# A change to a kernel

A Trainium2 kernel in raw Bass. Each change is traced through the code before it is run; then its result is given, and at the end why.

## The inputs

From the reference program:

~~~python
D_MODEL = 1024
BATCH = 1
SEQ = 256
DEPTH = 2
N_MIXERS = 2
N_A_LAYERS = (DEPTH + N_MIXERS - 1) // N_MIXERS
N_B_LAYERS = DEPTH // N_MIXERS
ATTN_HEAD_DIM = 128
ATTN_HEADS = D_MODEL // ATTN_HEAD_DIM
MOBA_BLOCK = 256
MOBA_TOPK = 3
Q_CHUNK = 128
ROPE_THETA = 10000.0
SSM_EXPAND = 2
SSM_D_INNER = SSM_EXPAND * D_MODEL
SSM_HEAD_DIM = 64
SSM_HEADS = SSM_D_INNER // SSM_HEAD_DIM
SSM_GROUPS = 8
SSM_HEADS_PER_GROUP = SSM_HEADS // SSM_GROUPS
SSM_STATE = 128
SSM_CONV = 4
SSM_CHUNK = 128
SSM_CONV_DIM = SSM_D_INNER + 2 * SSM_GROUPS * SSM_STATE
SSM_IN_DIM = SSM_D_INNER + SSM_CONV_DIM + SSM_HEADS
D_FF = 2816
EPS = 1e-6
DEPTH_2 = 1
HG_HEADS = 8
HG_DK = 128
HG_DV = D_MODEL // HG_HEADS
HG_CHUNK = 64
RET_HEADS = 8
RET_DV = D_MODEL // RET_HEADS
RET_DK = RET_DV // 2
RET_CHUNK = 128
ROPE_BASE = 10000.0
HG_Q = HG_HEADS * HG_DK
HG_V = HG_HEADS * HG_DV
RET_Q = RET_HEADS * RET_DK
RET_V = RET_HEADS * RET_DV
D_IN = sum(SPLITS)
_drawn_inputs = setup_inputs
def setup_inputs(seed=0):
    out = dict(first_inputs(seed))
    for name, value in second_inputs(seed + 1).items():
        if name != "x":
            out[name + "_2"] = value
    return out
def setup_inputs(seed=0):
    import zlib
    import numpy as np
    out = dict(_drawn_inputs(seed))
    spreads = {}
    factors = {'attn_q_norm': 4.641,
     'attn_k_norm': 5.414,
     'ssm_conv_b': 3.041,
     'norm_g_2': 6.492,
     'b_ada_2': 6.115,
     'hg_lb_logits_2': 8.0,
     'hg_norm_g_2': 8.0,
     'ret_norm_g_2': 8.0}
    for name, (base, spread) in spreads.items():
        noise = np.random.default_rng([zlib.crc32(name.encode()), seed]).standard_normal(out[name].shape)
        drawn = base * np.exp(spread * noise) if base else spread * noise
        out[name] = __import__('jax').numpy.asarray(drawn.astype(out[name].dtype))
    for name, factor in factors.items():
        out[name] = (out[name] * factor).astype(out[name].dtype)
    return out
~~~

## The kernel

This version passes the check below. Parts that the changes do not touch are left out, as marked.

~~~python
from contextlib import ExitStack
import numpy as np
import concourse.bass as bass
from concourse import mybir
F32 = mybir.dt.float32
R32 = mybir.dt.float32r
I32 = mybir.dt.int32
U32 = mybir.dt.uint32
ALU = mybir.AluOpType
ACT = mybir.ActivationFunctionType
X_AXIS = mybir.AxisListType.X
P = 128
SEQ = 256
TT = SEQ // P
D = 1024
KD = D // P
# ... lines 17 to 31 left out
CONVD = DI + 2 * NB
# ... lines 33 to 105 left out
def build(nc, w, out):
    with ExitStack() as ctx:
        sems = {}
        def sem(name):
            if name not in sems:
                sems[name] = ctx.enter_context(nc.semaphore(name))
            return sems[name]
# ... lines 113 to 165 left out
        psum = ctx.enter_context(nc.psum_tensor("psum", [P, 8, 512], F32))
# ... lines 167 to 298 left out
        def split_hi(act, unit, step=0, per=0):
# ... lines 300 to 305 left out
            act.activation(w_hi[:, slot, :], raw[:, slot, :], ACT.Copy).then_inc(sem("hi_ready"), 1)
# ... lines 307 to 331 left out
        def linear_unit(pe, unit, k0, tiles, a_hi, a_lo, banks, ready=None):
            hi, lo = use_unit(pe, unit)
            for kk in range(4):
                k = k0 + kk
                if ready:
                    pe.wait_ge(sem(ready[0]), ready[1] + k + 1)
                for t in range(TT):
                    to = psum[:, banks[t], :]
                    a, b = a_hi[:, k, t * P:(t + 1) * P], a_lo[:, k, t * P:(t + 1) * P]
                    pe.matmul(to, a, hi[:, kk, :], start=k == 0, stop=False)
                    pe.matmul(to, a, lo[:, kk, :], start=False, stop=False)
                    m = pe.matmul(to, b, hi[:, kk, :], start=False, stop=k == tiles - 1)
            m.then_inc(sem("unit_used"), 1)
        def linear_chunk(pe, unit, k0s, a_hi, a_lo, banks, ready=None):
            for j, k0 in enumerate(k0s):
                linear_unit(pe, unit + j, k0, k0s[-1] + 4, a_hi, a_lo, banks, ready)
        def turned_chunk(pe, unit, banks, ready=None, between=None):
            for j in range(2):
                hi, lo = use_unit(pe, unit + j)
                for kk in range(4):
                    k = 4 * j + kk
                    if ready:
                        pe.wait_ge(sem(ready[0]), ready[1] + k + 1)
                    for c in range(4):
                        to = psum[:, banks[c // 2], (c % 2) * SEQ:(c % 2 + 1) * SEQ]
                        a, b = hi[:, kk, c * P:(c + 1) * P], lo[:, kk, c * P:(c + 1) * P]
# ... lines 358 to 378 left out
        def norm_act(act, n, gain, deferred, late_unit=UNITS):
            if not deferred:
                squares(act, n)
                act.wait_ge(sem("rstd"), n + 1)
                for cs in HALVES:
                    act.activation(xn[:, 1, cs], x[:, 1, cs], ACT.Copy, scale=rstd[:, 1:2]).then_inc(sem("xn_1"), 1)
# ... lines 385 to 389 left out
        def hT_hi_tiles(act, n, gain, ks):
            for k in ks:
                act.wait_ge(sem("xT"), KD * n + (k | 1) + 1)
                act.activation(hT_hi[:, k, :], turned_x(n, k), ACT.Copy, scale=col(gain[0], gain[1] + k))\
# ... lines 394 to 434 left out
        def norm_pe(pe, n, deferred, xn_before=0):
            for k in range(KD):
                for t in range(TT):
                    if k % 4 == 0:
                        if not deferred:
                            pe.wait_ge(sem(f"xn_{t}"), xn_before + k // 4 + 1)
                        elif n:
# ... lines 442 to 483 left out
        def ffn_pe(pe, f, n, before_last=None):
            u0, done = FIRST_UNIT[f], NFC * FFNS.index(f)
            def columns(u, banks, step=0, per=0, ready=False, half_way=None):
# ... lines 487 to 489 left out
                hi, lo = (part[:, slot, :].rearrange("p (k n) -> p k n", k=KD) for part in (w_hi, w_lo))
                for k in range(KD):
# ... lines 492 to 495 left out
                    elif u == 0:
# ... lines 497 to 499 left out
                    sides = [(psum[:, banks[i], :].rearrange("p (s n) -> p s n", s=2), i * P) for i in range(2)]
                    for both, at_ in sides:
                        pe.matmul(both, hi[:, k, at_:at_ + P], hT[:, k, :, :], start=k == 0, stop=False, skip_group_check=True)
                    for both, at_ in sides:
                        m = pe.matmul(both[:, 0, :], lo[:, k, at_:at_ + P], hT_hi[:, k, :], start=False,
# ... lines 505 to 517 left out
            def down(u, c, step=0, per=0, first=False):
# ... lines 519 to 521 left out
                hi, lo = (part[:, slot, :].rearrange("p (k n) -> p k n", k=2) for part in (w_hi, w_lo))
                for k in range(2):
                    for t in range(TT):
                        a, b = hidT_hi[:, k, t * P:(t + 1) * P], hidT_lo[:, k, t * P:(t + 1) * P]
                        for h in range(2):
                            to, cs = psum[:, 4 + 2 * t + h, :], slice(512 * h, 512 * h + 512)
                            pe.matmul(to, a, hi[:, k, cs], start=first and k == 0, stop=False)
                            pe.matmul(to, a, lo[:, k, cs], start=False, stop=False)
                            m = pe.matmul(to, b, hi[:, k, cs], start=False, stop=False)
                m.then_inc(sem("unit_used"), 1)
            def last_down(u, c):
                hi, lo = (part[:, u % SLOTS, :].rearrange("p (k n) -> p k n", k=2) for part in (w_hi, w_lo))
                pe.wait_ge(sem("lo_ready"), u + 1)
                pe.wait_ge(sem("ffn_hidT"), done + c + 1)
                for h in range(2):
                    cs = slice(512 * h, 512 * h + 512)
                    for t in range(TT):
                        for k in range(2):
                            to = psum[:, 4 + 2 * t + h, :]
                            a, b = last_hidT_hi[:, k, t * P:(t + 1) * P], last_hidT_lo[:, k, t * P:(t + 1) * P]
                            pe.matmul(to, a, hi[:, k, cs], start=False, stop=False)
                            pe.matmul(to, a, lo[:, k, cs], start=False, stop=False)
                            m = pe.matmul(to, b, hi[:, k, cs], start=False, stop=k == 1)
# ... lines 545 to 561 left out
        def ffn_act(act, f, n):
            u0, done = FIRST_UNIT[f], NFC * FFNS.index(f)
            def gate_part(u, c, step=0, per=0):
# ... lines 565 to 567 left out
                act.activation(silu_g[:, :, :], psum[:, b:b + 2, SEQ:2 * SEQ], ACT.Copy).then_inc(sem("ffn_part"), 1)
            def up_part(u, c, step=0, per=0):
# ... lines 570 to 572 left out
                act.activation(hid[:, :, :], psum[:, b:b + 2, SEQ:2 * SEQ], ACT.Copy).then_inc(sem("ffn_part"), 1)
# ... lines 574 to 576 left out
            def hidden_hi(c, to=hidT_hi):
                act.wait_ge(sem("ffn_hid"), done + c + 1)
                act.activation(to[:, :, :], hid[:, :, :], ACT.Copy).then_inc(sem("ffn_hidT_hi"), 1)
# ... lines 580 to 607 left out
        def ffn_dve(dve, f, before_last=None, with_ada=False):
# ... lines 609 to 627 left out
            def hidden_lo(c, hi=hidT_hi, lo=hidT_lo):
                dve.wait_ge(sem("ffn_hidT_hi"), done + c + 1)
                dve.tensor_tensor(lo[:, :, :], hid[:, :, :], hi[:, :, :].bitcast(F32), ALU.subtract)\
# ... lines 631 to 775 left out
        def start_act(act):
            start_act_loads(act)
            act.wait_ge(sem("const1_in"), 32)
            act.activation(table_use[:, :], ident[:, 0:1], ACT.Copy)
            act.wait_ge(sem("cols"), 1)
            def first_hi(k):
                cs = slice(k * UNIT // 4, (k + 1) * UNIT // 4)
                act.activation(w_hi[:, 0, cs], raw[:, 0, cs], ACT.Copy).then_inc(sem("first_hi" if k < 3 else "hi_ready"), 1)
# ... lines 784 to 879 left out
        def attn_pe(pe):
# ... lines 881 to 891 left out
            def wo_tile(j, k):
                n = BY_ROWS[j][1]
                hi, lo = use_unit(pe, u + j)
                pe.wait_ge(sem("oT"), k + 1)
                for t in range(TT):
                    to = psum[:, pair_banks(n)[t], :]
                    a, b = (o[:, k % 4, t * P:(t + 1) * P] for o in (oT_hi[k // 4], oT_lo[k // 4]))
                    pe.matmul(to, a, hi[:, k % 4, :], start=k == 0, stop=False)
                    pe.matmul(to, a, lo[:, k % 4, :], start=False, stop=False)
                    m = pe.matmul(to, b, hi[:, k % 4, :], start=False, stop=k == HEADS - 1)
# ... lines 902 to 946 left out
        def attn_act(act):
# ... lines 948 to 950 left out
            for i in range(12):
# ... lines 952 to 954 left out
                if i % 2:
# ... lines 956 to 958 left out
                    for t in range(TT):
                        act.activation(to[:, t, :], psum[:, pair_banks(c)[t], :], ACT.Copy, scale=rstd[:, t:t + 1])\
# ... lines 961 to 981 left out
        def head_slot_act(act, slot):
            h = head_in(slot, 3)
            if h is not None:
                act.wait_ge(sem("o_ready"), h + 1)
                act.activation(oT_hi[h // 4][:, h % 4, :], psum[:, 7, 0:SEQ], ACT.Copy).then_inc(sem("oT_hi"), 1)
            h = head_in(slot, 0)
            if h is not None:
# ... lines 989 to 991 left out
                act.activation(qkT[:, h % 2, :, :], psum[:, 4, :].rearrange("p (j n) -> p j n", j=2), ACT.Copy)\
                   .then_inc(sem("qkT"), 1)
            h = head_in(slot, 2)
            if h is not None:
# ... lines 996 to 998 left out
                act.activation(probT[:, h % 2, :], psum[:, 6, 0:3 * P], ACT.Copy).then_inc(sem("probT"), 1)
# ... lines 1000 to 1047 left out
            split_lo(dve, u + 1 + SLOTS)
            for h in range(2):
                dve.wait_ge(sem("unit_used"), u + 3 + h)
                add_half(dve, h, pair_banks(h))
        def qk_norm_dve(dve, c):
            cs = slice(4 * c, 4 * c + 4)
            n0 = QKV_COLUMNS[c]
            dve.wait_ge(sem("qk_sq"), c + 1)
            dve.tensor_reduce(qk_ss[:, :, cs], heads(qk_sq[:, :, :]), X_AXIS, ALU.add).then_inc(sem("qk_ss"), 1)
            dve.wait_ge(sem("qk_ss"), c + 1)
            part = SCALE ** -2 if n0 < D else 1.0
            dve.tensor_scalar(qk_ms[:, :, cs], qk_ss[:, :, cs], part / HD, part * EPS, ALU.mult, ALU.add)\
               .then_inc(sem("qk_ms"), 1)
        def rope_dve(dve, c):
            order = in_order(dve, "vector_order")
            name, both, one, two = roped_chunk(c)
            dve.wait_ge(sem("rope_tables"), 8)
            cos, sin = (rope_c[name, part] for part in ("cos", "sin"))
            order(dve.tensor_tensor(rope_a[:, :, :, :], both, by_head(cos[:, :, :, :].rearrange("p t a d -> p t (a d)")),
                                    ALU.mult),
                  dve.tensor_tensor(rope_b[:, :, :, 0:HALF], two, by_head(sin[:, :, 0, :]), ALU.mult),
                  dve.tensor_tensor(rope_b[:, :, :, HALF:HD], one, by_head(sin[:, :, 1, :]), ALU.mult))
            if name == "q":
                dve.tensor_tensor(both, rope_a[:, :, :, :], rope_b[:, :, :, :], ALU.add).then_inc(sem("roped"), 1)
            else:
                order(dve.tensor_tensor(rope_a[:, :, :, :], rope_a[:, :, :, :], rope_b[:, :, :, :], ALU.add))
                dve.wait_ge(sem("qk_rstd"), c + 1)
                r_ = qk_rstd[:, :, 4 * c:4 * c + 4].unsqueeze(3).broadcast_to([P, TT, 4, HD])
                dve.tensor_tensor(both, rope_a[:, :, :, :], r_, ALU.mult).then_inc(sem("roped"), 1)
        def bias_dve(dve, slot):
            order = in_order(dve, "vector_order")
            h = head_in(slot, 1)
            if h is not None:
                dve.wait_ge(sem("scores"), h + 1)
                diagonal = psum[:, 5, 0:3 * P].rearrange("p (b k) -> p b k", k=P)[:, 0:3:2, :]
                order(dve.tensor_tensor(diagonal, diagonal, c1("causal").unsqueeze(1).broadcast_to([P, 2, P]), ALU.add))
                order(*(dve.tensor_reduce(top_s[:, h, t:t + 1], psum[:, 5, SEEN[t]], X_AXIS, ALU.max)
                        for t in range(TT)))
                dve.wait_ge(sem("qk_rstd"), 1 + 2 * (h // 4))
                dve.scalar_tensor_tensor(bias_s[:, h, :], top_s[:, h, :], -1.0, q_scale(h), ALU.mult, ALU.mult)\
                   .then_inc(sem("bias"), 1)
        def prob_dve(dve, slot):
            order = in_order(dve, "vector_order")
            h = head_in(slot, 3)
            if h is not None:
                dve.wait_ge(sem("oT_hi"), h + 1)
                to, hi = (o[h // 4][:, h % 4, :] for o in (oT_lo, oT_hi))
                dve.tensor_tensor(to, psum[:, 7, 0:SEQ], hi.bitcast(F32), ALU.subtract).then_inc(sem("oT"), 1)
            h = head_in(slot, 1)
            if h is not None:
                dve.wait_ge(sem("exps"), 2 * h + 2)
                order(dve.reciprocal(inv_s[:, h, :], sum_s[:, h, :]))
                for t in range(TT):
                    dve.tensor_scalar(prob[:, h % 2, SEEN[t]], prob[:, h % 2, SEEN[t]], inv_s[:, h, t:t + 1], None,
                                      ALU.mult).then_inc(sem("prob"), 1)
        def add_to_x(dve, stage, units, banks):
            u = FIRST_UNIT[stage]
            for h in range(2):
                for j in range(units - 1):
                    split_lo(dve, u + units * h + j + SLOTS)
                dve.wait_ge(sem("unit_used"), u + units * (h + 1))
                add_half(dve, h, banks[h])
                if h == 0:
                    split_lo(dve, u + units - 1 + SLOTS)
        def add_half(dve, h, banks):
            cs = slice(512 * h, 512 * h + 512)
            for t in range(TT):
                dve.tensor_tensor(x[:, t, cs], psum[:, banks[t], :], x[:, t, cs], ALU.add).then_inc(sem("x_added"), 1)
        CHUNKS = CONVD // 512
        X_CHUNKS = DI // 512
        B_CHUNKS = NB // 512
        ITEMS = GROUPS * TT
        DT_CHUNK = FIRST_UNIT["ssm_dt"] - FIRST_UNIT["ssm_xbc"] >> 1
        SUMS_CHUNK = DT_CHUNK + 1
        def xbc_unit(c):
            if c < DT_CHUNK:
                return FIRST_UNIT["ssm_xbc"] + 2 * c
            return FIRST_UNIT["ssm_xbc_last"] + 2 * (c - DT_CHUNK)
        def cum(i):
            g, t = divmod(i, TT)
# ... lines 1128 to 1133 stand in the diff
            src = w["ssm_w_in"][0].rearrange("(k p) n -> p k n", p=P)[:, :, DI + CONVD:DI + CONVD + SH]
            dst = raw[:, u % SLOTS, 0:KD * SH].rearrange("p (k n) -> p k n", k=KD)
            load_unit(sp, u, [(dst[:, k:k + 4, :], src[:, k:k + 4, :]) for k in (0, 4)])
            load_linear(sp, "ssm_xbc_last", "ssm_w_in", DI + 512 * DT_CHUNK, (0, 4), CHUNKS - DT_CHUNK)
            load_linear(sp, "ssm_z", "ssm_w_in", 0, (0, 4), DI // 512)
            for i, (h, q) in enumerate(OUT_UNITS):
                u = FIRST_UNIT["ssm_out"] + i
                load_unit(sp, u, [(raw_unit(u % SLOTS)[:, k:k + 2, :], src)
                                  for k, src in halves_of("ssm_w_out", 4 * q, 512 * h)])
        def ssm_pe(pe):
            keep_busy(pe, BUSY_BEFORE_XN)
            norm_pe(pe, 4, False)
            def step_sizes():
                use_unit(pe, FIRST_UNIT["ssm_dt"])
                slot = FIRST_UNIT["ssm_dt"] % SLOTS
                to = psum[:, 6, 0:SEQ]
                for k in range(KD):
                    a, b = (part[:, slot, k * SH:k * SH + P] for part in (w_hi, w_lo))
                    pe.matmul(to, a, hT_hi[:, k, :], start=k == 0, stop=False)
                    pe.matmul(to, a, hT_lo[:, k, :], start=False, stop=False)
                    m = pe.matmul(to, b, hT_hi[:, k, :], start=False, stop=k == KD - 1)
                m.then_inc(sem("unit_used"), 1)
            def turn_steps():
                pe.wait_ge(sem("head_rows"), 1)
                for t in range(TT):
                    m = pe.transpose(psum[:, 6, SEQ + t * SH:SEQ + (t + 1) * SH], head_rows[0:SH, t * P:(t + 1) * P],
                                     ident[0:SH, 0:SH])
                m.then_inc(sem("dt_turned"), 1)
            for c in range(CHUNKS):
                if c == DT_CHUNK:
                    step_sizes()
                if c >= 2:
                    pe.wait_ge(sem("conv_out"), 4 * (c - 1))
                b = 2 * (c % 2)
                turned_chunk(pe, xbc_unit(c), (b, b + 1), ("hT", KD * 4) if c == 0 else None,
                             turn_steps if c == DT_CHUNK else None)
                if 1 <= c <= X_CHUNKS:
                    ssm_turn(pe, c - 1)
                if c == SUMS_CHUNK:
                    pe.wait_ge(sem("a_dt"), 1)
                    for t in range(TT):
                        pe.matmul(psum[:, 7, t * SH:(t + 1) * SH], c1("runsum"), per_token["a_dt"][:, t, :],
                                  start=True, stop=True)
                    pe.matmul(psum[:, 7, 2 * SH:3 * SH], ones, per_token["a_dt"][:, 0, :], start=True, stop=True)
                    for t in range(TT):
                        m = pe.matmul(psum[0:SH, 6, t * P:(t + 1) * P], per_token["a_dt"][:, t, :], c1("runsum"),
# ... lines 1180 to 1198 stand in the diff
                if g:
                    pe.wait_ge(sem("within"), 3 * (g - 1) + 2 + t)
                else:
                    pe.wait_ge(sem("rows"), X_CHUNKS)
                pe.wait_ge(sem("xbc"), 4 * (CHUNKS - 1) if g < GROUPS // 2 else 4 * CHUNKS)
                pe.matmul(psum[:, 4 + t, 0:SEQ - t * P], bcT[:, g, t * P:(t + 1) * P], bcT[:, GROUPS + g, t * P:SEQ],
                          start=True, stop=True).then_inc(sem("ssm_scores"), 1)
            def outputs(i):
                g, t = divmod(i, TT)
                pe.wait_ge(sem("within"), 3 * g + 1 + 2 * t)
                pe.wait_ge(sem("xdt"), i + 1)
                if i >= 2:
                    pe.wait_ge(sem("y"), i - 1)
                parts = ([(cross[:, g % 2, :, :], 0)] if t else []) + [(cum(i), t)]
                for hh in range(HPG):
                    for n, (weights, rows) in enumerate(parts):
                        for half in range(2):
                            ts = slice(64 * half, 64 * half + 64)
                            m = pe.matmul(psum[ts, 6 + i % 2, hh * SP:(hh + 1) * SP], weights[:, hh, ts],
                                          xdt[:, rows, hh, :], start=n == 0, stop=n == len(parts) - 1)
# ... lines 1219 to 1225 stand in the diff
                for kk in range(4):
                    k, b = 4 * q + kk, 2 + 2 * (q % 2) + kk // 2
                    for t in range(TT):
                        at_ = (kk % 2) * SEQ + t * P
                        m = pe.transpose(psum[:, b, at_:at_ + P], y[:, t, k * P:(k + 1) * P], ident)
                    m.then_inc(sem("y_turned"), 1)
            for j in range(ITEMS // 2):
                z_unit(j)
                if j == 0:
                    pe.wait_ge(sem("a_sum"), 2)
                    pe.wait_ge(sem("head_rows"), 2)
                scores(2 * j)
                scores(2 * j + 1)
                if j:
                    outputs(2 * j - 2)
                    outputs(2 * j - 1)
                if j == 6:
                    turn_y(0)
            pe.wait_ge(sem("z"), 4)
            for i, (h, q) in enumerate(OUT_UNITS):
                linear_unit(pe, FIRST_UNIT["ssm_out"] + i, 4 * q, KI, yT_hi, yT_lo, OUT_BANKS[h], ("yT", 0))
                if i == 0:
                    outputs(ITEMS - 2)
                    outputs(ITEMS - 1)
                    turn_y(1)
                    pe.wait_ge(sem("y"), ITEMS)
                if i in (2, 3):
                    turn_y(i)
        def ssm_turn(pe, c):
            pe.wait_ge(sem("xbc"), 4 * (c + 1))
            if c:
                pe.wait_ge(sem("rows"), c)
            for i in range(4):
                for t in range(TT):
                    m = pe.transpose(psum[:, 4 + t, i * P:(i + 1) * P], xT[:, c % 2, i, t * P:(t + 1) * P], ident)
            m.then_inc(sem("rows_ready"), 1)
        def ssm_act(act):
            norm_act(act, 4, ("mix_norm", KD), False, FIRST_UNIT["ssm_xbc"] - 1 + SLOTS)
            def copy_rows(c):
                act.wait_ge(sem("rows_ready"), c + 1)
# ... lines 1266 to 1272 stand in the diff
            def cross_exps(g):
                act.wait_ge(sem(f"cum_in_{g // 2 % 2}"), 16 * (g // 4 + 1))
                if g >= 2:
                    act.wait_ge(sem("ssm_out"), TT * (g - 1))
                for hh in range(HPG):
                    act.activation(cross[:, g % 2, hh, :], cum(TT * g + 1)[:, hh, :], ACT.Exp,
                                   bias=per_head["rest"][:, HPG * g + hh:HPG * g + hh + 1]).then_inc(sem("crossed"), 1)
            for c in range(CHUNKS):
                if c == DT_CHUNK:
                    act.wait_ge(sem("unit_used"), FIRST_UNIT["ssm_dt"] + 1)
                    act.wait_ge(sem("rows"), X_CHUNKS)
                    act.activation(head_rows[0:SH, :], psum[0:SH, 6, 0:SEQ], ACT.Copy).then_inc(sem("head_rows"), 1)
                    split_hi(act, FIRST_UNIT["ssm_dt"] + SLOTS)
                    act.wait_ge(sem("per_head_in"), 48)
                    act.activation(per_head["a_rate"][:, :], per_head["a_rate"][:, :], ACT.Exp)\
                       .then_inc(sem("a_rate"), 1)
                u = xbc_unit(c)
                split_hi(act, u + SLOTS)
                if c == CHUNKS - 1:
                    act.wait_ge(sem("a_sum"), 2)
                    cross_exps(0)
                if c == DT_CHUNK:
                    act.wait_ge(sem("dt_abs"), 1)
                    act.activation(per_token["dt_exp"][:, :, :], per_token["dt_a"][:, :, :], ACT.Exp, scale=-1.0)\
                       .then_inc(sem("dt_exp"), 1)
                act.wait_ge(sem("unit_used"), u + 2)
                if c >= 2:
                    act.wait_ge(sem("xbc"), 4 * (c - 1))
                for i in range(4):
                    tile = 4 * c + i
                    act.activation(conv[:, c % 2, i, :], psum[:, 2 * (c % 2) + i // 2, (i % 2) * SEQ:(i % 2 + 1) * SEQ],
                                   ACT.Copy, scale=taps[:, (TAPS - 1) * 32 + tile:(TAPS - 1) * 32 + tile + 1])\
                       .then_inc(sem("conv_first"), 1)
                if c == SUMS_CHUNK:
                    act.wait_ge(sem("a_sums"), 1)
                    act.activation(head_rows[0:SH, :], psum[0:SH, 6, 0:SEQ], ACT.Copy).then_inc(sem("head_rows"), 1)
                    act.wait_ge(sem("head_rows"), 2)
                    act.dma_start(cum_dram[:, :], head_rows[0:SH, :]).then_inc(sem("cum_stored"), 16)
                if c == CHUNKS - 1:
                    exps(0)
                    exps(1)
                split_hi(act, u + 1 + SLOTS)
                if 1 <= c <= X_CHUNKS:
                    copy_rows(c - 1)
                if c == CHUNKS - 1:
                    cross_exps(1)
                for i in range(4):
                    tile = 4 * c + i
                    if tile == 4 * CHUNKS - 2:
                        split_hi(act, FIRST_UNIT["ssm_z"] + SLOTS)
                    act.wait_ge(sem("conv_out"), tile + 1)
                    if i == 0 and 2 <= c < X_CHUNKS:
                        act.wait_ge(sem("rows_ready"), c - 1)
                    to = xT[:, c % 2, i, :] if c < X_CHUNKS else bcT[:, tile - 4 * X_CHUNKS, :]
                    act.activation(to, conv[:, c % 2, i, :], ACT.Silu, bias=col("ssm_conv_b", tile))\
                       .then_inc(sem("xbc"), 1)
            def group_squares(q):
                if q < 2:
                    act.wait_ge(sem("y_gated_early"), q + 1)
                else:
                    act.wait_ge(sem("y_gated"), q - 1)
                for t in range(TT):
                    for g in (2 * q, 2 * q + 1):
                        cs = slice(GW * g, GW * (g + 1))
                        act.activation(z[:, t, cs], y[:, t, cs], ACT.Square, accum_out=y_ss[:, t, g:g + 1])\
                           .then_inc(sem("y_ss"), 1)
            def group_scale(q):
                act.wait_ge(sem("y_rstd"), q + 1)
                for t in range(TT):
                    for g in (2 * q, 2 * q + 1):
                        cs = slice(GW * g, GW * (g + 1))
                        act.activation(y[:, t, cs], y[:, t, cs], ACT.Copy, scale=y_rstd[:, t, g:g + 1])\
                           .then_inc(sem("y_scaled"), 1)
            def silu_z(q):
                act.wait_ge(sem("z"), q + 1)
                zq = z[:, :, 512 * q:512 * (q + 1)]
                act.activation(zq, zq, ACT.Silu).then_inc(sem("z_silu"), 1)
            def turned_y(q):
                for k in range(4 * q, 4 * q + 4):
                    act.wait_ge(sem("y_turned"), (k | 1) + 1)
                    act.activation(yT_hi[:, k, :], y_bank(k), ACT.Copy, scale=col("ssm_norm", k))\
# ... lines 1354 to 1395 left out
        def ssm_pool(pool):
# ... lines 1397 to 1415 left out
            for i in range(ITEMS):
# ... lines 1417 to 1429 left out
                if i == 1:
                    pool.wait_ge(sem("xbc"), 4 * CHUNKS)
# ... lines 1432 to 1444 left out
        def ssm_dve(dve):
# ... lines 1446 to 1469 left out
            for c in range(CHUNKS):
# ... lines 1471 to 1507 left out
                if c == CHUNKS - 1:
                    differences(0)
                    differences(1)
                for j in range(2):
                    if c == CHUNKS - 1 and j:
# ... lines 1513 to 1516 left out
                    for back in range(1, TAPS):
# ... lines 1518 to 1525 left out
                        else:
                            for step in steps:
                                step.then_inc(sem("conv_out"), 1)
                if c < CHUNKS - 1:
# ... lines 1530 to 1580 left out
        NT = len(TURNED)
# ... lines 1582 to 1596 left out
        def second_pe(pe):
# ... lines 1598 to 1612 left out
            for i in range(TICKS):
# ... lines 1614 to 1616 left out
                hi, lo = use_unit(pe, u + 2 * NT + i)
                for kk in range(4):
                    k = 4 * j + kk
                    if i == TICKS - 1 and kk == 3:
                        turn_m(0)
                    for t in range(TT):
                        to = psum[:, pair_banks(c)[t], :]
                        a, b = hT_hi[:, k, t * P:(t + 1) * P], hT_lo[:, k, t * P:(t + 1) * P]
                        pe.matmul(to, a, hi[:, kk, :], start=k == 0, stop=False)
                        pe.matmul(to, a, lo[:, kk, :], start=False, stop=False)
                        m = pe.matmul(to, b, hi[:, kk, :], start=False, stop=k == KD - 1)
# ... lines 1628 to 1636 left out
            hi, lo = use_unit(pe, u + 3)
            for t in range(TT):
                to = psum[:, pair_banks(1)[t], :]
                for kk in range(4):
                    a, b = mT_hi[:, 4 + kk, t * P:(t + 1) * P], mT_lo[:, 4 + kk, t * P:(t + 1) * P]
                    pe.matmul(to, a, hi[:, kk, :], start=False, stop=False)
                    pe.matmul(to, a, lo[:, kk, :], start=False, stop=False)
                    m = pe.matmul(to, b, hi[:, kk, :], start=False, stop=kk == 3)
# ... lines 1645 to 1751 left out
        def second_act(act):
# ... lines 1753 to 1758 left out
            def hi_of_h(k):
                act.wait_ge(sem("h_act" if k & 2 else "h_dve"), 2 * (k // 4) + k % 2 + 1)
                act.activation(hT_hi[:, k, :], h_tmp[:, k, :], ACT.Copy).then_inc(sem("hT_hi"), 1)
# ... lines 1762 to 1772 left out
            def leave(c):
# ... lines 1774 to 1782 left out
                elif n0 < HG_Z:
                    act.activation(hg_v[:, :, cs], src, ACT.Copy).then_inc(sem("in2_out"), 1)
                elif n0 < RQ:
                    act.activation(gate_a[:, :, cs], src, ACT.Silu).then_inc(sem("in2_out"), 1)
                elif n0 < RV:
                    act.activation(ret_qk[:, :, (n0 - RQ) // 512, :], src, ACT.Copy).then_inc(sem("in2_out"), 1)
                elif n0 < RZ:
                    act.activation(ret_v[:, :, cs], src, ACT.Copy).then_inc(sem("in2_out"), 1)
                elif n0 < GA:
# ... lines 1792 to 1807 left out
            def hi_of_m(half):
                for k in range(4 * half, 4 * half + 4):
                    act.wait_ge(sem("m_turned"), (k | 1) + 1)
                    act.activation(mT_hi[:, k, :], psum[:, 4 + k // 2, (k % 2) * SEQ:(k % 2 + 1) * SEQ], ACT.Copy)\
# ... lines 1812 to 1824 left out
            for t in range(TT):
                act.wait_ge(sem("rstd"), 8 + t)
                act.activation(xn[:, t, 0:512], scaled[:, t, 0:512], ACT.Copy, scale=rstd[:, t:t + 1])\
                   .then_inc(sem(f"final_{t}"), 1)
        def second_act_tick(act, i):
# ... lines 1830 to 1842 left out
            if i == K_ROWS + 1:
                for b in range(2):
                    act.wait_ge(sem("hg_k_turned"), b + 1)
                    act.activation(hg_k_rows[:, 8 * b:8 * b + 8, :],
                                   psum[:, 4 + 2 * b:6 + 2 * b, :].rearrange("p b (n c) -> p (b n) c", c=P), ACT.Copy)\
                       .then_inc(sem("hg_k_rows"), 1)
            if i == STATES_12 + 1:
                act.wait_ge(sem("hg_updates"), 1)
                act.activation(hg_s[0][:, :, :], psum[:, 4:6, :].rearrange("p b (h e) -> p (b h) e", e=P), ACT.Copy)\
                   .then_inc(sem("hg_s1"), 1)
            if i == OUT_A + 1:
                for t in range(TT):
                    act.wait_ge(sem("out_a_ready"), t + 1)
                    act.activation(out_a[:, t, :].rearrange("p (b n) -> p b n", b=2), psum[:, 4 + 2 * t:6 + 2 * t, :],
                                   ACT.Copy).then_inc(sem("out_a"), 1)
# ... lines 1858 to 1860 left out
            if i == RET_TURN + 1:
                for j in range(4):
                    act.wait_ge(sem("ret_turned"), j + 1)
                    act.activation(ret_T[:, j, :, :], psum[:, 4 + j, :].rearrange("p (a n) -> p a n", a=2), ACT.Copy)\
                       .then_inc(sem("ret_T"), 1)
            if i == RET_STATE + 1:
                act.wait_ge(sem("ret_state_ready"), 1)
                act.activation(ret_state[:, :, :], psum[:, 4, :].rearrange("p (j e) -> p j e", e=P), ACT.Copy)\
                   .then_inc(sem("ret_state"), 1)
            if i == OUT_B + 1:
                act.wait_ge(sem("head_ss"), TT)
                for t in range(TT):
                    act.wait_ge(sem("out_b_ready"), t + 1)
                    act.activation(out_b[:, t, :].rearrange("p (j a e) -> p a j e", a=2, e=P),
                                   psum[:, 4 + 2 * t:6 + 2 * t, :].rearrange("p a (j e) -> p a j e", e=P), ACT.Copy)\
# ... lines 1876 to 2223 left out
~~~

## The check

Each version is built for the chip and then run in the instruction-level simulator with its race detector on. The run must end, and the outputs must be finite and agree with the reference within bounds. A version can fail by a data race, a semaphore race, a deadlock, NaN or inf, wrong values, a read of memory that it has not written, or a refusal by the build. The simulator fills memory that was never written with NaN and refuses most reads of bytes that still belong to an earlier tile.

## Change 1, to the kernel above

~~~diff
--- before.py
+++ after.py
@@ -1128,6 +1128,7 @@
             return (cum_early, cum_late)[g // 2 % 2][:, HPG * (g % 2):HPG * (g % 2 + 1), t * P:(t + 1) * P]
         OUT_UNITS = [(0, 0), (1, 0), (0, 1), (1, 1), (0, 2), (0, 3), (1, 2), (1, 3)]
         OUT_BANKS = ((0, 1), (6, 7))
+        Z_BANKS = ((0, 1), (2, 3), (2, 3), (0, 1))
         def ssm_sp(sp):
             load_linear(sp, "ssm_xbc", "ssm_w_in", DI, (0, 4), DT_CHUNK)
             u = FIRST_UNIT["ssm_dt"]
@@ -1180,19 +1181,23 @@
                                       start=True, stop=True)
                     m.then_inc(sem("a_sums"), 1)
             def z_unit(j):
+                banks = Z_BANKS[j // 2]
                 q, k0 = j // 2, 4 * (j % 2)
                 if j % 2 == 0:
                     pe.wait_ge(sem("conv_out"), 4 * (CHUNKS - 1))
-                    if q:
-                        pe.wait_ge(sem("z"), q)
+                    if q == 1:
+                        pe.wait_ge(sem("conv_out"), 4 * CHUNKS)
+                    elif q:
+                        pe.wait_ge(sem("z"), 2 if q == 2 else 1)
                 hi, lo = use_unit(pe, FIRST_UNIT["ssm_z"] + j)
                 for kk in range(4):
                     k = k0 + kk
                     for t in range(TT):
                         a, b = hT_hi[:, k, t * P:(t + 1) * P], hT_lo[:, k, t * P:(t + 1) * P]
-                        pe.matmul(psum[:, t, :], a, hi[:, kk, :], start=k == 0, stop=False)
-                        pe.matmul(psum[:, t, :], a, lo[:, kk, :], start=False, stop=False)
-                        m = pe.matmul(psum[:, t, :], b, hi[:, kk, :], start=False, stop=k == KD - 1)
+                        to = psum[:, banks[t], :]
+                        pe.matmul(to, a, hi[:, kk, :], start=k == 0, stop=False)
+                        pe.matmul(to, a, lo[:, kk, :], start=False, stop=False)
+                        m = pe.matmul(to, b, hi[:, kk, :], start=False, stop=k == KD - 1)
                 m.then_inc(sem("unit_used"), 1)
             def scores(i):
                 g, t = divmod(i, TT)
@@ -1219,7 +1224,9 @@
                 m.then_inc(sem("ssm_out"), 1)
             def turn_y(q):
                 pe.wait_ge(sem("y_scaled"), 4 * (q + 1))
-                if q == 1:
+                if q == 0:
+                    pe.wait_ge(sem("z"), 3)
+                elif q == 1:
                     pe.wait_ge(sem("within"), 3 * GROUPS)
                 elif q:
                     pe.wait_ge(sem("yT"), 4 * (q - 1))
@@ -1266,7 +1273,8 @@
                 act.activation(xs[:, :, 512 * c:512 * (c + 1)], psum[:, 4:6, :], ACT.Copy).then_inc(sem("rows"), 1)
             def copy_z(q):
                 act.wait_ge(sem("unit_used"), FIRST_UNIT["ssm_z"] + 2 * q + 2)
-                act.activation(z[:, :, 512 * q:512 * (q + 1)], psum[:, 0:TT, :], ACT.Copy).then_inc(sem("z"), 1)
+                b = Z_BANKS[q][0]
+                act.activation(z[:, :, 512 * q:512 * (q + 1)], psum[:, b:b + TT, :], ACT.Copy).then_inc(sem("z"), 1)
             def exps(i):
                 act.wait_ge(sem("ssm_diff"), HPG * (i + 1))
                 act.activation(cum(i), cum(i), ACT.Exp).then_inc(sem("decay"), 1)
~~~

### Trace

1. Hunks in order.
   - Hunk 1 adds `Z_BANKS = ((0, 1), (2, 3), (2, 3), (0, 1))`, one PSUM bank pair per z quarter q.
   - Hunk 2 changes `z_unit`. The matmul target becomes `psum[:, banks[t], :]`. The start waits become conv_out 28 for all q, plus conv_out 32 for q=1, z≥2 for q=2 and z≥1 for q=3. Before, q waited for z≥q.
   - Hunk 3 gives `turn_y(0)` a wait for z≥3. Its banks are unchanged.
   - Hunk 4 makes `copy_z` read `psum[:, b:b + TT, :]` with b = 0, 2, 2, 0.

2. Constants. SEQ is 256, so TT=2. CONVD is 2048+2048=4096, so CHUNKS=8. X_CHUNKS=4, GROUPS=8 and ITEMS=16. The z loop has j=0..7, so q=0,0,1,1,2,2,3,3 and k0=0,4 alternately. The index `Z_BANKS[j // 2]` stays within 0..3. Each matmul writes 512 fp32, exactly one bank. `psum[:, b:b + TT, :]` is [128, 2, 512], matching the z slice, with b+TT at most 4.

3. q=0, units 0 and 1, banks 0,1. The last earlier user is chunk c=6, since b = 2*(6%2) = 0. A chunk makes four conv_out increments, and `act.wait_ge(sem("conv_out"), tile + 1)` indexes them by tile, so 28 covers chunks 0 to 6. The chunk loop relies on the same release: c=7 waits for 24 before reusing chunk 5's banks. The bodies of the DVE taps are partly left out; the printed use of conv_out has the chunk's PSUM reads finished at that count. q=0 is unchanged.

4. q=1, unit 2 at j=2, banks 2,3. Is chunk 7 still being read? Chunk 7 used b=2, so banks 2 and 3. ACT reads them for `conv_first`, and DVE reads them for the taps. The new wait is `4 * CHUNKS` = 32, the final count, which includes tiles 28..31. ACT's own reads precede conv_first, which the DVE sum consumes to form those tiles. A wait for 28 would have left bank 3 open; the added branch is what covers it.

5. Can the wait for 32 deadlock? In ACT's program the chunk loop waits for `conv_out` up to 32, and no `copy_z` call is printed in it; the calls lie in left-out lines after it. The old wait for z≥1 at j=2 therefore already needed conv_out 32. One place where ACT could depend on z inside the loop is `split_hi(act, FIRST_UNIT["ssm_z"] + SLOTS)` at tile 30. This wants at most z unit 0 used, which PE issues at j=0. The new wait is implied by the old one, so no cycle comes from it.

6. What did the old z≥1 at j=2 protect besides banks 0,1? PE now may run unit 2 before copy_z(0); behind it in PE order come scores(4), scores(5), outputs(2), outputs(3) and unit 3.
   - scores(4), g=2, t=0 waits for within≥5, and scores(5) for within≥6, which free banks 4,5.
   - outputs(2) waits for within≥4, xdt≥3 and y≥1. outputs(3) waits for within≥6, xdt≥4 and y≥2.
   - bcT for g<4 uses tiles g and 8+g. Index 11 is in chunk 6, so xbc≥28 suffices; g≥4 waits for 32.

   None of these takes its ordering from z. outputs(1) at j=1 already used `cross` with no z wait before it.

7. Could copy_z(0) read overwritten data? It waits for unit_used ssm_z+2 and reads banks 0,1. PE writes nothing in banks 0,1 in units 2,3 or in units 4,5; the next writer is unit 6. The PSUM rule in the Trainium skill makes two engines on one bank and quadrant a collision; ACT on 0,1 with PE on 2,3 uses different banks.

8. q=2, unit 4 at j=4, banks 2,3. The previous content is q=1, read by copy_z(1). The wait is z≥2. z is incremented once per copy_z by ACT, and the Trainium skill describes ScalarE's queue as strict FIFO, so z=2 means copies 0 and 1 have completed. copy_z(1) itself waits for unit_used ssm_z+4, the end of unit 3.

9. q=3, unit 6 at j=6, banks 0,1. The conditional gives `2 if q == 2 else 1`, so z≥1. Is that too weak? Banks 0,1 last held q=0, and z≥1 is exactly its copy; PE also saw z≥2 at j=4. copy_z(2) may be running then, on banks 2,3. They are disjoint.

10. `turn_y(0)` at j=6, after unit 6 and between units 6 and 7. Its banks are b = 2 + kk//2 = 2,3. These held q=2, so copy_z(2) must be done: z≥3 is now waited there. Does this hang? copy_z(2) needs unit_used ssm_z+6, given by unit 5 at j=5. In the old code z≥3 was waited even earlier, before unit 6, so ACT must reach copy_z(2) without anything later from PE. The new wait is later in PE order and asks for nothing new.

11. Accumulation across that interleave. Unit 6 starts banks 0,1 with `start=k == 0`, turn_y(0) transposes into banks 2,3, and unit 7 continues banks 0,1 with k=4..7. Per the skill's page on PSUM, a start clears only its own bank's bits, so the partial sums of q=3 survive. q=1 and q=2 are each complete within two units, with only banks 4 to 7 written between them. Had q=3 kept banks 2,3, the transpose would have destroyed it; the table avoids this.

12. End of the loop. `pe.wait_ge(sem("z"), 4)` precedes the first out unit into OUT_BANKS[0] = (0,1), so copy_z(3) has finished reading 0,1. For i=2, turn_y(2) reuses banks 2,3 and waits for yT≥4, the release of turn_y(0)'s banks. turn_y(1) and turn_y(3) use banks 4,5, unchanged.

13. Semaphore side. unit_used is still incremented by PE in the same order and number; z still gets four increments from one engine; conv_out's final value is 32. Every new wait asks for an attainable value. SBUF columns of z per q are unchanged, and group_squares keeps its own gates. `Z_BANKS` is defined in the enclosing scope before `z_unit` and `copy_z` run. No SBUF space is added.

14. Weighing. These reuses of banks 0 to 3 have their release: chunk 7 to q=1 by conv_out 32, q=1 to q=2 by z≥2, q=0 to q=3 by z≥1, q=2 to turn_y(0) by z≥3, and q=3 to the out units by z≥4. The riskiest new access is unit 2 writing banks 2,3 right behind chunk 7, closed by `pe.wait_ge(sem("conv_out"), 4 * CHUNKS)`. The residual doubt is the left-out DVE and ACT lines. The forecast is a pass.

Verdict before the run: it passes the check (chance of passing: 92 in 100).

### Result

The version passed the check. It also gave the right result on a Trainium2 chip.

## Why change 1 passed

A near version failed with a data race:

~~~text
PsumBankConflict: PSUM bank conflict (core 0): PE WRITE(psum) and the earlier DVE READ(psum) both use PSUM bank 3, partitions 0-31, and nothing orders them: the earlier instruction is DVE instruction #594 and engine PE is only synchronized with DVE instructions through #588.
[cut]
~~~

From that version to this one:

~~~diff
--- before.py
+++ after.py
@@ -1186,5 +1186,7 @@
                 if j % 2 == 0:
                     pe.wait_ge(sem("conv_out"), 4 * (CHUNKS - 1))
-                    if q >= 2:
+                    if q == 1:
+                        pe.wait_ge(sem("conv_out"), 4 * CHUNKS)
+                    elif q:
                         pe.wait_ge(sem("z"), 2 if q == 2 else 1)
                 hi, lo = use_unit(pe, FIRST_UNIT["ssm_z"] + j)
~~~

The edit is most fragile at the start of q=1. `Z_BANKS[1]` sends unit 2 of z (j=2) to banks 2 and 3. Chunk c=7 used the same pair, since `b = 2 * (c % 2)` gives 2. The first wait, `4 * (CHUNKS - 1)` = 28, covers chunks 0 to 6 only. `pe.wait_ge(sem("conv_out"), 4 * CHUNKS)` = 32 holds PE until chunk 7's tiles are formed.

The near version had `if q >= 2:`, so q=1 passed with 28 alone. Its message names a PE write and an earlier DVE read on bank 3, with PE synchronized with DVE only through #588 while the read is #594. Bank 3 is `banks[1]` of q=1. The PE instruction is not named; likely it is unit 2's t=1 matmul against a tap read of chunk 7.

Other reuses are closed by z≥2 for q=2, z≥1 for q=3, z≥3 in `turn_y(0)`, and z≥4 before the out units.

The rule comes from the message, and the Trainium skill's PSUM page agrees: two engines may not access one bank and quadrant at once.

The trace in hindsight. The forecast was right. Step 4 decided it: it found chunk 7 on banks 2 and 3 and said that a wait for 28 would leave bank 3 open, which the near version's run shows.

Steps 3 and 4 took from the printed use of `conv_out` that the DVE tap reads end before its increments; those lines are left out. Steps 5 and 10 placed the `copy_z` calls, and step 5 the wait inside `split_hi`, without seeing them. Step 6's claim that nothing else depended on z also rested partly on unseen DVE, ACT and Pool lines. The pass settles these doubts for the simulator, and the chip gave the right result.

To carry over. When a change moves an accumulation to other PSUM banks, find for each new bank the last reader on every engine, and check that the wait's count covers that reader, not only the reader of the old banks.
